# A change to a kernel

A Trainium2 kernel in raw Bass. Each change is traced through the code before it is run; then its result is given, and at the end why.

## The inputs

From the reference program:

~~~python
D_MODEL = 1024
BATCH = 1
SEQ = 1024
DEPTH = 1
DEC_BATCH = 8
DEC_SEQ = 4
PAST_LEN = 2048
PAGE_SIZE = 128
N_HEADS = 8
HEAD_DIM = 64
ATT_WIDTH = N_HEADS * HEAD_DIM
CONV_GROUPS = 8
CONV_GROUP_CH = 64
CONV_CH = CONV_GROUPS * CONV_GROUP_CH
CONV_WIDTH = 3
D_FF = 4 * D_MODEL
Q_BLOCK = 128
EPS = 1e-6
N_MOD = 6
SB_SCALE = 1.0 / math.sqrt(HEAD_DIM)
SB_BIAS_INIT = -8.0
IN_SPLITS = (ATT_WIDTH,) * 3 + (CONV_CH,) * 3 + (D_MODEL,) * 2
IN_WIDTH = sum(IN_SPLITS)
IN_OFFSETS = np.cumsum(IN_SPLITS)[:-1].tolist()
kernel_name = "stickbreak_shortconv_gated_hybrid_step"
_drawn_inputs = setup_inputs
def setup_inputs(seed: int = 0) -> dict:
    key = jax.random.key(seed)
    ks = jax.random.split(key, 24)
    n_pages = PAST_LEN // PAGE_SIZE
    n_used = DEC_BATCH * n_pages
    n_phys = n_used + max(1, n_used // 4)
    f32 = jnp.float32
    nrm = lambda k, s, scale: jax.random.normal(k, s, f32) * scale
    page_table = jax.random.permutation(ks[7], n_phys)[:n_used].reshape(DEC_BATCH, n_pages).astype(jnp.int32)
    return {
        "x_prompt": nrm(ks[0], (BATCH, SEQ, D_MODEL), 1.0),
        "x_sample": nrm(ks[1], (DEC_BATCH, DEC_SEQ, D_MODEL), 1.0),
        "c_prompt": nrm(ks[2], (BATCH, D_MODEL), 1.0),
        "c_sample": nrm(ks[3], (DEC_BATCH, D_MODEL), 1.0),
        "cache_k": nrm(ks[4], (DEPTH, n_phys, PAGE_SIZE, N_HEADS, HEAD_DIM), 1.0),
        "cache_v": nrm(ks[5], (DEPTH, n_phys, PAGE_SIZE, N_HEADS, HEAD_DIM), 1.0),
        "state_conv": nrm(ks[6], (DEPTH, DEC_BATCH, CONV_WIDTH - 1, CONV_CH), 1.0),
        "page_table": page_table,
        "rms_g1": 1.0 + nrm(ks[8], (DEPTH, D_MODEL), 0.02),
        "rms_g2": 1.0 + nrm(ks[9], (DEPTH, D_MODEL), 0.02),
        "w_ada": nrm(ks[10], (DEPTH, D_MODEL, N_MOD * D_MODEL), 0.2 * D_MODEL ** -0.5),
        "b_ada": nrm(ks[11], (DEPTH, N_MOD * D_MODEL), 0.01),
        "w_in": nrm(ks[12], (DEPTH, D_MODEL, IN_WIDTH), D_MODEL ** -0.5),
        "q_norm_g": 1.0 + nrm(ks[13], (DEPTH, HEAD_DIM), 0.02),
        "k_norm_g": 1.0 + nrm(ks[14], (DEPTH, HEAD_DIM), 0.02),
        "sb_bias": SB_BIAS_INIT + nrm(ks[22], (DEPTH, N_HEADS), 0.1),
        "conv_w": nrm(ks[15], (DEPTH, CONV_WIDTH, CONV_CH), CONV_WIDTH ** -0.5),
        "conv_b": nrm(ks[16], (DEPTH, CONV_CH), 0.01),
        "w_att_out": nrm(ks[17], (DEPTH, ATT_WIDTH, D_MODEL), ATT_WIDTH ** -0.5),
        "w_conv_out": nrm(ks[18], (DEPTH, CONV_CH, D_MODEL), CONV_CH ** -0.5),
        "w_o": nrm(ks[19], (DEPTH, D_MODEL, D_MODEL), D_MODEL ** -0.5),
        "w_mlp1": nrm(ks[20], (DEPTH, D_MODEL, D_FF), D_MODEL ** -0.5),
        "w_mlp2": nrm(ks[21], (DEPTH, D_FF, D_MODEL), D_FF ** -0.5),
    }
def setup_inputs(seed=0):
    import zlib
    import numpy as np
    out = dict(_drawn_inputs(seed))
    spreads = {}
    factors = {'cache_k': 8.0,
     'cache_v': 8.0,
     'rms_g2': 8.0,
     'b_ada': 2.856,
     'q_norm_g': 8.0,
     'k_norm_g': 2.93,
     'sb_bias': 8.0,
     'conv_b': 64.0,
     'w_att_out': 8.0,
     'state_conv': 5.905}
    for name, (base, spread) in spreads.items():
        noise = np.random.default_rng([zlib.crc32(name.encode()), seed]).standard_normal(out[name].shape)
        drawn = base * np.exp(spread * noise) if base else spread * noise
        out[name] = __import__('jax').numpy.asarray(drawn.astype(out[name].dtype))
    for name, factor in factors.items():
        out[name] = (out[name] * factor).astype(out[name].dtype)
    return out
~~~

## The kernel

This version passes the check below. Parts that the changes do not touch are left out, as marked.

~~~python
from contextlib import ExitStack
from collections import namedtuple
import numpy as np
import concourse.bass as bass
from concourse import mybir
F32 = mybir.dt.float32
F32R = mybir.dt.float32r
I32 = mybir.dt.int32
ALU = mybir.AluOpType
ACT = mybir.ActivationFunctionType
ds = bass.ds
P = 128
# ... lines 13 to 17 left out
T = SEQ + NS
NCH = 3
CH = T // NCH
LASTP = SEQ - 2 * CH
HD = 64
# ... lines 23 to 28 left out
DB = D // P
# ... lines 30 to 36 left out
SUB = T // 4
GRP = 4
# ... lines 39 to 58 left out
def by_blocks(blocks):
    return [(b, c) for b in blocks for c in range(NCH)]
# ... lines 61 to 82 left out
class Plan:
# ... lines 84 to 121 left out
    def add(self, kind, u, c, eng, banks):
        n = len(self.groups)
        both = banks if kind == "s" else (banks[(n - self.base) % len(banks)],)
        before = sorted({self.held[x] for x in both if x in self.held})
        self.groups.append(Group(kind, u, c, both[0], eng, self.counts[eng] + 1, before))
# ... lines 127 to 129 left out
        for x in u if isinstance(u, tuple) else (u,):
            self.end[x] = n + 1
    def start(self, name):
        self.base = len(self.groups)
        self.phase[name] = (self.base, dict(self.counts))
# ... lines 135 to 146 stand in the diff
            self.add("v", (8, 9, 10, 11), t, "a", a6)
        self.start("mix")
        for i in range(12):
            for c in range(NCH):
# ... lines 151 to 163 left out
        at = 0
# ... lines 165 to 179 left out
                    for c in range(NCH):
                        self.add("m2", self.m2_unit[p, d // 4], (p, d, c), "d", (at % 8,))
                        at += 1
                    self.half_end[self.half_at["m2", p, d // 4, d // 2 % 2]] = len(self.groups)
# ... lines 184 to 190 stand in the diff
GROUP_OF = {(x.kind, *x.c): n for n, x in enumerate(GROUPS) if x.kind in ("m1", "s", "m2")}
HALVES = PLAN.halves
BY_ACT = [*range(14, 42)]
def plain_unit(i):
# ... lines 195 to 259 left out
RAW = raw_order()
RAW_OF = {x: i for i, x in enumerate(RAW)}
NRAW = 3
# ... lines 263 to 273 left out
KV = kv_order()
KV_OF = {x[:2]: i for i, x in enumerate(KV)}
NKV = 3
# ... lines 277 to 291 left out
def program(nc, a):
    ctx = ExitStack()
    with ctx:
        here = [1152]
        def put(name, shape, dt, at=None):
            size = int(np.prod(shape[1:])) * 4
            if at is None:
                at = here[0]
                here[0] += (size + 31) // 32 * 32
            assert at + size <= 229344, (name, at + size)
            return nc.alloc_sbuf_tensor_at(name, shape, dt, offset=at)
# ... lines 303 to 313 left out
        gain1 = put("gain1", [P, 8], F32)
        tail = put("tail", [P, CB, 18], F32)
        pages = put("pages", [1, DEC_B * PAGES], I32)
        zero = put("zero", [P, 1], F32)
        eps = put("eps", [P, 1], F32)
        raw = [put(f"raw{s}", [P, 1024], F32) for s in range(NRAW)]
        wh = [put(f"wh{s}", [P, 1024], F32R) for s in (0, 1)]
        wl = [put(f"wl{s}", [P, 1024], F32R) for s in (0, 1)]
        act8_at = here[0]
        act8 = put("act8", [P, DB, T], F32)
        hid0 = here[0]
        hH = put("hH", [P, DB, T], F32R)
        hL = put("hL", [P, DB, T], F32R)
        W = here[0]
        top = [W]
        def inw(name, shape, dt, at=None):
# ... lines 330 to 332 left out
            return put(name, shape, dt, at=at)
# ... lines 334 to 337 left out
        at_at = top[0]
        AT = [inw(f"AT{s}", [P, 512], F32) for s in (0, 1)]
# ... lines 340 to 343 left out
        ring_at = top[0]
# ... lines 345 to 350 left out
        osel = inw("osel", [P, ATT], F32)
        xt = inw("xt", [P, DB, T], F32, at=W)
        wvH = inw("wvH", [P, DB, ATT], F32R, at=sets_at)
        wvL = inw("wvL", [P, DB, ATT], F32R, at=ring_at + 8192)
        rst = inw("rst", [P, T], F32, at=up_at)
# ... lines 356 to 363 stand in the diff
        qsqL = inw("qsqL", [P, 2, CH], F32R, at=gt_at + 8 * CH)
        oyH = inw("oyH", [P, DB, T], F32R, at=W)
        oyL = inw("oyL", [P, DB, T], F32R, at=W + 4 * DB * T)
        h2H = inw("h2H", [P, DB, T], F32R, at=W)
        h2L = inw("h2L", [P, DB, T], F32R, at=W + 4 * DB * T)
# ... lines 369 to 378 left out
        rel = [put(f"rel{s}", [P, CH], F32, at=tables_at + 4 * CH * s) for s in (0, 1)]
        rsq = [put("rsq0", [P, CH], F32, at=tables_at + 8 * CH), put("rsq1", [P, CH], F32, at=s3_at)]
        acc = (rel[0], rel[1], rsq[0])
        part = [put(f"part{n}", [P, 2, SUB], F32, at=tables_at + 8 * SUB * n if n < 2 else cT_at) for n in range(3)]
        y_samp = put("y_samp", [P, DB, NS], F32, at=ones_at)
        mixH = put("mixH", [P, DB, T], F32R, at=hid0)
        mixL = put("mixL", [P, DB, T], F32R, at=hid0 + 4 * DB * T)
        hidH = [put(f"hidH{s}", [P, 2, T], F32R, at=hid_at[s]) for s in (0, 1)]
        hidL = [put(f"hidL{s}", [P, 2, T], F32R, at=hid_at[s] + 8 * T) for s in (0, 1)]
        tH = [put(f"t{n + 1}H", [P, 4, HALF], F32R, at=hid0 + 16 * T * n) for n in range(3)]
        tL = [put(f"t{n + 1}L", [P, 4, HALF], F32R, at=hid0 + 16 * T * n + 8 * T) for n in range(3)]
        tH.append(h2H[:, 0:4, HALF:T])
        tL.append(h2L[:, 0:4, HALF:T])
        tu = [put(f"t{n + 1}u", [P, 4, HALF], F32, at=hid0 + 16 * T * n) for n in range(3)]
        tf = [put(f"t{n + 1}f", [P, 4, HALF], F32, at=hid0 + 16 * T * n + 8 * T) for n in range(3)]
        tu.append(put("t4u", [P, DB, T], F32, at=W)[:, 0:4, HALF:T])
        tf.append(put("t4f", [P, DB, T], F32, at=W + 4 * DB * T)[:, 0:4, HALF:T])
        psum = ctx.enter_context(nc.psum_tensor("psum", [P, 8, 512], F32))
        bank = [psum[:, b, :] for b in range(8)]
        sz_ps, ada_ps, st_ps, o_ps = bank[2][:, 0:P], bank[3][:, 0:P], bank[4][:, 0:P], bank[6][:, 0:P]
        O_ps, g_ps = bank[7], bank[7][:, 0:64]
        def sm(name, lo=0, hi=None):
            b, e = SMALL[name]
            return small[:, b + lo:e if hi is None else b + hi]
# ... lines 403 to 408 left out
        S = {n: ctx.enter_context(nc.semaphore(n)) for n in """
            small_in tables_in x_in0 x_in1 x_in2 x_in3 x_in4 x_in5 x_in6 x_in7 consts raw_in0 raw_in1 raw_in2 split pool_step wv_done
            ada_in0 ada_in1 ada_in2 ada_in3 ada_in4 ada_in5 ada_in6 ada_in7 ada_in8 ada_in9 ada_in10 ada_in11 ada_in12
            ada_in13 ada_in14 ada_in15 squares_added csig c_ready split_high gain_ready squares_in_acc ada_copied ada_turned conv_first squares rms_done rstd dense_done bank_dve bank_act dve_step act_step
            ada_done mods_done scaled h_hi h_lo h_sample head_ready qk_sq qk_sq_hi qk_sq_lo qk_sum qk_rs qk_ready kout vout
            z_done beta_done scan_done a_done at_done at_out0 at_out1 av_done o_out
# ... lines 415 to 420 left out
        def chunk(c):
            return slice(c * CH, (c + 1) * CH)
        samp = slice(SEQ, T)
        first_cols = (slice(0, 2 * CH), slice(2 * CH, SEQ))
        QK_N = 24
# ... lines 426 to 435 left out
        def source_of(i, n=512):
# ... lines 437 to 440 left out
            return raw[RAW_OF["dense", x.u] % NRAW][:, at:at + n]
        def quarter(which, n, half):
            return (h2H, h2L)[which][:, 4 * n:4 * n + 4, HALF * half:HALF * half + HALF]
# ... lines 444 to 448 left out
        def _(sp):
            sp.dma_start(small[:, :], a["small"]).then_inc(S["small_in"], 16)
            def load_raw(i):
                kind, n = RAW[i]
                if i >= NRAW:
                    before, m = RAW[i - NRAW]
                    if before == "dense":
                        sp.wait_ge(S["split"], splits_of(m))
                    else:
                        sp.wait_ge(S["ada_done"], ADA_NTH[m] + 1)
                unit = PLAN.where[n] if kind == "dense" else W_ADA + n
                sp.dma_start(raw[i % NRAW][:, :], a["weights"][unit]).then_inc(S[f"raw_in{i % NRAW}"], 16)
            def load_kv(i):
                kind, m, _ = KV[i]
                g, j = ITEMS[m]
                if i >= NKV:
                    before, mm, _ = KV[i - NKV]
                    sp.wait_ge(S["s_z"] if before == "k" else S["s_av"], mm + 1)
                elif i > 0:
                    sp.wait_ge(S["dense_done"], MIX0)
                else:
                    sp.wait_ge(S["ada_done"], 16)
# ... lines 471 to 477 left out
            for b in range(DB):
                sp.dma_start(xt[:, b, :], a["xT"][:, b, :]).then_inc(S[f"x_in{b}"], 16)
            order = load_order()
            load_raw(0)
# ... lines 482 to 490 stand in the diff
                    load_kv(i)
                else:
                    load_raw(i)
            done = max(i for _, which, i in order if not which) + 1
# ... lines 495 to 515 left out
            for u in range(PLAN.merge0, PLAN.mlp0):
# ... lines 517 to 528 left out
                i = RAW_OF["dense", u]
                if i + NRAW >= done:
                    load_raw(i + NRAW)
            for i in range(RAW_OF["dense", PLAN.mlp0 - 1] + NRAW + 1, len(RAW)):
                load_raw(i)
# ... lines 534 to 540 left out
        def _(pool):
            steps = [0]
            def mark(inst):
                inst.then_inc(S["pool_step"], 1)
                steps[0] += 1
            mark(pool.memset(zero[:, :], 0.0))
# ... lines 547 to 549 left out
            pool.wait_ge(S["pool_step"], steps[0])
            pool.sem_inc(S["consts"], 1)
            def split(u):
                i = RAW_OF["dense", u]
# ... lines 554 to 557 left out
                src = raw[i % NRAW]
                if u in BY_ACT:
                    pool.wait_ge(S["split_high"], BY_ACT.index(u) + 1)
                else:
                    mark(pool.tensor_tensor(wh[u % 2][:, :], src[:, :], zero[:, 0:1].to_broadcast([P, 1024]), ALU.add))
                    pool.wait_ge(S["pool_step"], steps[0])
                pool.tensor_tensor(wl[u % 2][:, :], src[:, :], wh[u % 2][:, :].bitcast(F32), ALU.subtract)\
                    .then_inc(S["split"], 1)
            def split_v(u):
                i = RAW_OF["dense", u]
                n = slice((u - 8) * P, (u - 7) * P)
                pool.wait_ge(S["h_lo"], 2 * DB)
                pool.wait_ge(S["h_sample"], 1)
                pool.wait_ge(S[f"raw_in{i % NRAW}"], 16 * (i // NRAW + 1))
                src = raw[i % NRAW][:, :].rearrange("p (k n) -> p k n", k=DB)
# ... lines 573 to 579 stand in the diff
            def weights_a(k):
                st = STEPS[k]
                for h in (0, 1):
                    x = 2 * k + h
                    b = beta[x % 4]
# ... lines 585 to 592 left out
            split(12)
            split(13)
            ends = {PLAN.free_at(u): u for u in range(14, 42)}
            for k in range(TICKS):
                if k < NSTEP:
                    weights_a(k)
                if k in DENSE_A and DENSE_A[k] + 1 in ends:
                    split(ends[DENSE_A[k] + 1])
                if k in ITEM_AT:
                    sample_a(ITEM_AT[k])
                if k in DENSE_B and DENSE_B[k] + 1 in ends:
                    split(ends[DENSE_B[k] + 1])
            for u in range(42, PLAN.mlp0):
                split(u)
            def weight_sums(p):
                u, v = PLAN.m1_unit[p, 0], PLAN.m1_unit[p, 1]
                i, j = RAW_OF["dense", u], RAW_OF["dense", v]
                a11, a12 = raw[i % NRAW][:, 0:512], raw[i % NRAW][:, 512:1024]
                a21, a22 = raw[j % NRAW][:, 0:512], raw[j % NRAW][:, 512:1024]
                first = PLAN.half_at["s", p, 0]
                pool.wait_ge(S[f"raw_in{j % NRAW}"], 16 * (j // NRAW + 1))
                if p > PLAIN:
                    pool.wait_ge(S["split"], PLAN.mlp0 + PLAN.half_at["s", p - 1, 4] + 1)
                else:
                    pool.wait_ge(S["hid_lo"], tiles_before(PLAIN))
                mark(pool.tensor_tensor(s3[:, :], a11, a21, ALU.subtract))
                pool.wait_ge(S["pool_step"], steps[0])
                mark(pool.tensor_tensor(a21, a21, a22, ALU.add))
                pool.wait_ge(S["pool_step"], steps[0])
                pool.wait_ge(S["split"], PLAN.mlp0 + first + 2)
                mark(pool.tensor_tensor(a11, a21, a11, ALU.subtract))
                pool.wait_ge(S["pool_step"], steps[0])
                pool.tensor_tensor(a12, a12, a11, ALU.subtract).then_inc(S["weight_sums"], 1)
                pool.wait_ge(S["weight_sums"], p - PLAIN + 1)
            for i, half in enumerate(HALVES):
                if half.what == "S2":
                    weight_sums(half.pair)
                if plain_unit(i):
                    if half.what == 0:
                        pool.wait_ge(S["split_high"], len(BY_ACT) + i + 2)
                        x, xl = wh[i // 2 % 2][:, :], wl[i // 2 % 2][:, :]
                        pool.tensor_tensor(xl, source_of(i, 1024), x.bitcast(F32), ALU.subtract).then_inc(S["split"], 2)
# ... lines 635 to 637 left out
                pool.tensor_tensor(xl, source_of(i), x.bitcast(F32), ALU.subtract).then_inc(S["split"], 1)
        @block.tensor
        def _(pe):
            pe.wait_ge(S["consts"], 1)
            def release(g):
                for eng, at in GROUPS[g].before:
                    pe.wait_ge(S["bank_dve"] if eng == "d" else S["bank_act"], at)
            def three(out, triples, within=None, ready=None):
                n, end = 0, 3 * len(triples) - 1
                for xh, xl, yh, yl in triples:
                    if ready:
                        ready(n // 3)
                    for x, y in ((xh, yh), (xl, yh), (xh, yl)):
                        mm = pe.matmul(out, x, y, start=n == 0, stop=n == end)
                        n += 1
                    if within:
                        within(n // 3 - 1)
# ... lines 655 to 660 stand in the diff
                pe.wait_ge(S["split"], u + 1)
                release(g)
                three(bank[GROUPS[g].bank][:, 0:CH],
                      [(*wcols(u, kt), src_h[:, kt, chunk(c)], src_l[:, kt, chunk(c)]) for kt in kts], within)\
                    .then_inc(S["dense_done"], 1)
            def ada(m, out):
# ... lines 667 to 670 left out
                else:
                    i = RAW_OF["ada", m]
                    pe.wait_ge(S[f"raw_in{i % NRAW}"], 16 * (i // NRAW + 1))
                    src = raw[i % NRAW]
                for kt in range(DB):
                    at = 32 * (kt % 4)
                    mm = pe.matmul(out[at:at + 32, :], cT[:, kt, :], src[:, kt * P:(kt + 1) * P],
                                   start=kt < 4, stop=kt >= 4, tile_position=(0, at))
                mm.then_inc(S["ada_done"], 1)
            for b in range(0, DB, 2):
                pe.wait_ge(S["squares_added"], b // 2 + 1)
                for c in range(NCH):
                    mm = pe.matmul(bank[c][:, 0:CH], ones[:, :], sqx[b][:, chunk(c)], start=b == 0, stop=b == DB - 2)
                    if b == DB - 2:
                        mm.then_inc(S["rms_done"], 1)
            pe.wait_ge(S["c_ready"], 1)
            def first_units(kt, groups):
                pe.wait_ge(S["h_lo"], 2 * kt + 1)
                for g in groups:
                    u, c = GROUPS[g].u, GROUPS[g].c
                    out = bank[GROUPS[g].bank][:, 0:CH]
                    x, xl = wcols(u, kt)
                    pe.matmul(out, x, hH[:, kt, chunk(c)], start=kt == 0, stop=False)
                    pe.matmul(out, xl, hH[:, kt, chunk(c)], start=False, stop=False)
                    mm = pe.matmul(out, x, hL[:, kt, chunk(c)], start=False, stop=kt == DB - 1)
                    if kt == DB - 1:
# ... lines 697 to 719 stand in the diff
            def head_sums(g):
                pe.wait_ge(S["qk_sq_lo"], g + 1)
                if g >= 2:
                    pe.wait_ge(S["qk_rs"], g - 1)
# ... lines 724 to 730 stand in the diff
                if g >= 6:
                    head_sums(g - 6)
            pe.wait_ge(S["split"], 12)
            for t in range(9):
# ... lines 735 to 737 left out
                three(bank[GROUPS[g].bank][0:rows, :],
                      [(hH[:, kt, t * P:t * P + rows], hL[:, kt, t * P:t * P + rows], wvH[:, kt, :], wvL[:, kt, :])
                       for kt in range(DB)]).then_inc(S["dense_done"], 1)
                if t < 6:
                    head_sums(QK_N - 6 + t)
            pe.wait_ge(S["qk_ready"], QK_N)
            pe.wait_ge(S["bank_dve"], evictions("mix", "d"))
            pe.wait_ge(S["bank_act"], evictions("mix", "a"))
            def scores(k):
                st = STEPS[k]
                for h in (0, 1):
# ... lines 749 to 753 left out
                    if h == 1 and k - 1 in ADA_AT:
                        pe.wait_ge(S["ada_copied"], ADA_NTH[ADA_AT[k - 1]] - 7)
                    if h == 1 and k - 1 in ADA_TURN_AT:
                        pe.wait_ge(S["mods_done"], ADA_NTH[ADA_TURN_AT[k - 1]] + 1)
                    at = P * st.i + 512 * st.c
                    pe.matmul(bank[2 + h][:, 0:st.n], act8[half, st.p, P * st.i:P * st.i + P],
                              act8[half, NPAIR + st.p, at:at + st.n], start=True, stop=True).then_inc(S["z_done"], 1)
            def turn(k):
                st = STEPS[k]
                for h in (0, 1):
# ... lines 764 to 769 left out
                    for j in range(st.n // P):
                        mm = pe.transpose(bank[4 + h][:, j * P:(j + 1) * P], beta[x % 4][:, 1 + j * P:1 + (j + 1) * P], ident)
                    mm.then_inc(S["at_done"], 1)
            def values(k):
# ... lines 774 to 778 left out
                for j in range(st.n // P):
                    for h in (0, 1):
                        head = slice((2 * st.p + h) * HD, (2 * st.p + h + 1) * HD)
                        mm = pe.matmul(o_ps[HD * h:HD * h + HD, :], vsb[:, st.i + 4 * st.c + j, head], AT[h][:, j * P:(j + 1) * P],
                                       start=st.c == 0 and j == 0, stop=st.final and j == st.n // P - 1)
                        if j == st.n // P - 1:
                            mm.then_inc(S["av_done"], 1)
            def ada_turn(m, out):
                n = ADA_NTH[m]
                pe.wait_ge(S["ada_copied"], n - 7)
                pe.matmul(out[:, 0:9], ada_y[n % 2][:, :], sm("sel9"), start=True, stop=True).then_inc(S["ada_turned"], 1)
            def sample_scores(m, k):
# ... lines 791 to 800 left out
                for p in range(NPAIR):
                    for s in range(GRP):
                        keys = act8[:, NPAIR + p, samp] if j < 0 else ring[i % NKV][:, s, p * P:(p + 1) * P]
                        mm = pe.matmul(sz_ps[32 * s:32 * s + 32, 0:n], qb[:, GRP * g + s, 32 * p:32 * p + 32], keys,
                                       start=p == 0, stop=p == NPAIR - 1, tile_position=(0, 32 * s))
                mm.then_inc(S["s_z"], 1)
# ... lines 807 to 814 left out
            def sample_values(m):
# ... lines 816 to 824 left out
                for s in range(GRP):
                    mm = pe.matmul(O_ps[32 * s:32 * s + 32, :], sAT[m % 2][:, 32 * s:32 * s + 32], ring[i % NKV][:, s, :],
                                   start=False, stop=j == PAGES - 1, tile_position=(0, 32 * s))
                mm.then_inc(S["s_av"], 1)
            def gather(g):
# ... lines 830 to 832 left out
                for p in range(NPAIR):
                    mm = pe.matmul(g_ps[:, 16 * p:16 * p + 16], osel[:, p * P:(p + 1) * P], tb("selG"), start=True, stop=True)
                mm.then_inc(S["s_g"], 1)
            for k in range(TICKS):
# ... lines 837 to 849 left out
                if k in DENSE_B:
                    dense(DENSE_B[k], hH, hL)
                if k in ADA_AT:
                    pe.wait_ge(S["mods_done"], ADA_NTH[ADA_AT[k]])
# ... lines 854 to 863 left out
            for g in range(MERGE0, WO0):
# ... lines 865 to 867 left out
                dense(g, oyH, oyL, kts=range(4) if GROUPS[g].kind == "ya" else range(4, 8))
            def rms2(c, b):
# ... lines 870 to 874 left out
                pe.matmul(bank[5 + c][:, 0:CH], ones[:, :], acc[c][:, :] if b == 5 else sq[SQ_NTH[n] % 2][:, :],
# ... lines 876 to 878 left out
            def sums_within(n):
                return lambda kt: rms2(*sums_at[n, kt]) if (n, kt) in sums_at else None
            pe.wait_ge(S["s_o"], 2)
            for n in range(QK_N):
                if n < 6:
                    pe.wait_ge(S["mix_lo"], 20 + 2 * WO_ORDER[n][1])
                dense(WO0 + n, mixH, mixL, within=sums_within(n))
            def split_done(i):
                pe.wait_ge(S["split"], PLAN.mlp0 + i + 1)
            def m1(g):
                p, q, c = GROUPS[g].c
                i = PLAN.half_at["m1", p, q, 0]
                def ready(kt):
                    pe.wait_ge(S["h2_lo"], DB * c + (c == NCH - 1) + kt + 1)
                split_done(i + 1)
                release(g)
                three(bank[GROUPS[g].bank][:, 0:CH],
                      [(*wcols(i // 2, kt), h2H[:, kt, chunk(c)], h2L[:, kt, chunk(c)]) for kt in range(DB)],
                      sums_within(24 + g - MLP0) if g < MLP0 + 2 else None, ready if p == 0 and q == 0 else None)\
                    .then_inc(S["dense_done"], 1)
            def tokens(name):
                if name[0] == "T":
                    n = int(name[1]) - 1
                    return tH[n], tL[n]
                n, half = int(name[1]) - 1, int(name[2]) - 1
                return quarter(0, n, half), quarter(1, n, half)
            def winograd(g):
# ... lines 906 to 912 left out
                for t in (0, 1):
                    cols = slice(SUB * t, SUB * t + SUB)
                    mm = three(bank[GROUPS[g].bank + t][:, 0:SUB],
                               [(w[:, kt * P:kt * P + P], wlow[:, kt * P:kt * P + P], y[:, kt, cols], yl[:, kt, cols]) for kt in range(4)])
                mm.then_inc(S["dense_done"], 1)
            def m2(g):
# ... lines 919 to 925 left out
                three(bank[GROUPS[g].bank][:, 0:CH],
                      [(w[:, 256 * kt + P * (d % 2):256 * kt + P * (d % 2) + P], wlow[:, 256 * kt + P * (d % 2):256 * kt + P * (d % 2) + P],
                        hidH[p % 2][:, kt, chunk(c)], hidL[p % 2][:, kt, chunk(c)]) for kt in (0, 1)]).then_inc(S["dense_done"], 1)
# ... lines 929 to 936 left out
        def _(act):
            steps = [0]
            def mark(inst):
                inst.then_inc(S["act_step"], 1)
                steps[0] += 1
            def own():
                act.wait_ge(S["act_step"], steps[0])
# ... lines 944 to 946 left out
            act.activation(cT[:, :, 0:9], sm("cT").rearrange("p (k c) -> p k c", k=DB), ACT.Sigmoid).then_inc(S["csig"], 1)
# ... lines 948 to 951 left out
            def first_inverse(c):
                act.wait_ge(S["rms_done"], c + 1)
                mark(act.activation(rst[:, chunk(c)], bank[c][:, 0:CH], ACT.Ln, scale=1.0 / D, bias=eps[:, :]))
                own()
                act.activation(rst[:, chunk(c)], rst[:, chunk(c)], ACT.Exp, scale=-0.5).then_inc(S["rstd"], 1)
            def pair_copy(b):
                act.wait_ge(S["ada_done"], 2 * b + 2)
                if b >= 2:
                    act.wait_ge(S["ada_turned"], b - 1)
                act.activation(pair[b % 2][:, :, :].rearrange("p a n -> p (a n)"), bank[6 + b % 2][:, 0:2 * P], ACT.Copy)\
# ... lines 962 to 968 stand in the diff
            def first_hi(b, x):
                cols = first_cols[x]
                act.wait_ge(S["scaled"], 2 * b + x + 1)
                act.activation(hH[:, b, cols], xt[:, b, cols], ACT.Identity, bias=mods[:, b, 0:1]).then_inc(S["h_hi"], 1)
            first_inverse(0)
# ... lines 974 to 977 left out
            for b in range(DB):
                first_modulations(b)
                act.wait_ge(S["mods_done"], 2 * b + 2)
# ... lines 981 to 988 left out
            def square_qk(g):
# ... lines 990 to 992 left out
                act.activation(qsq[g % 2][:, :], act8[:, block_of(g), chunk(GROUPS[g].c)], ACT.Square).then_inc(S["qk_sq"], 1)
# ... lines 994 to 997 left out
            def inverse_qk(g):
# ... lines 999 to 1001 left out
                mark(act.activation(qrs[g % 2][:, :], bank[6 + g % 2][:, 0:CH], ACT.Ln, scale=1.0 / HD, bias=eps[:, :]))
# ... lines 1003 to 1009 left out
            for t in range(9):
# ... lines 1011 to 1013 left out
                act.activation(vsb[0:rows, t, :], bank[GROUPS[g].bank][0:rows, :], ACT.Copy).then_inc(S["bank_act"], 1)
# ... lines 1015 to 1019 left out
            act.wait_ge(S["qk_ready"], QK_N)
# ... lines 1021 to 1025 left out
            def probability(k):
                st = STEPS[k]
                for h in (0, 1):
# ... lines 1029 to 1032 left out
                    act.activation(beta[x % 4][:, 1:st.n + 1], bank[2 + h][:, 0:st.n], ACT.Sigmoid,
                                   bias=sm("bias8", 2 * st.p + h, 2 * st.p + h + 1), scale=SCALE).then_inc(S["beta_done"], 1)
            def turned(k):
# ... lines 1036 to 1039 left out
                act.activation(AT[1][:, 0:n], bank[5][:, 0:n], ACT.Copy).then_inc(S["at_out1"], 1)
# ... lines 1041 to 1049 left out
            def split_high(g):
                if g + 1 in ends:
# ... lines 1052 to 1055 left out
                    act.activation(wh[u % 2][:, :], raw[i % NRAW][:, :], ACT.Copy).then_inc(S["split_high"], 1)
# ... lines 1057 to 1064 left out
            def evict(g, k):
                kind, u, c = GROUPS[g].kind, GROUPS[g].u, GROUPS[g].c
                ps = bank[GROUPS[g].bank][:, 0:CH]
                if kind == "hc":
                    act.wait_ge(S["dense_done"], g + 1)
                    act.activation(gt[0][:, chunk(c)], ps, ACT.Copy).then_inc(S["bank_act"], 1)
                elif kind == "gate":
# ... lines 1072 to 1077 left out
                    act.activation(gt[n % 2][:, chunk(c)], ps, ACT.Sigmoid).then_inc(S["bank_act"], 1)
# ... lines 1079 to 1091 left out
            def split_hi(c):
                act.wait_ge(S["o_out"], 8 * NPAIR)
                act.wait_ge(S["s_o"], 2)
                act.activation(oyH[:, 0:NPAIR, chunk(c)], act8[:, 0:NPAIR, chunk(c)], ACT.Copy).then_inc(S["split_hi"], 1)
                act.wait_ge(S["yc_in"], 16 * CB)
                act.activation(oyH[:, NPAIR:DB, chunk(c)], act8[:, NPAIR:DB, chunk(c)], ACT.Copy).then_inc(S["split_hi"], 1)
# ... lines 1098 to 1122 left out
            for n, (b, c) in enumerate(MERGE_ORDER):
                act.wait_ge(S["mix_add"], n + 1)
                act.activation(mixH[:, MERGE_BLOCKS[b], chunk(c)], gate_place(b, 0)[:, chunk(c)], ACT.Copy).then_inc(S["mix_hi"], 1)
            def square2(n):
# ... lines 1127 to 1136 left out
                act.activation(out[:, :], act8[:, b, chunk(c)], ACT.Square).then_inc(S["squares2"], 1)
            def inverse2(c):
# ... lines 1139 to 1141 left out
                act.activation(rst2[:, chunk(c)], rst2[:, chunk(c)], ACT.Exp, scale=-0.5).then_inc(S["rstd2"], 1)
            seen = [0]
            def second_hi(c, blocks):
                for b in blocks:
                    seen[0] += 1
                    act.wait_ge(S["scaled2"], seen[0])
                    if b is None:
                        act.activation(h2H[:, :, samp], hs2[:, :, :], ACT.Copy).then_inc(S["h2_hi"], 1)
# ... lines 1150 to 1156 left out
            def half_high(g):
                for i in freed.get(g, ()):
# ... lines 1159 to 1167 left out
                    if x.what in ("S1", "S2", "S3", "S4"):
                        act.wait_ge(S["weight_sums"], x.pair - PLAIN + 1)
# ... lines 1170 to 1193 left out
            def plain(g, x):
# ... lines 1195 to 1198 left out
                act.activation(rel[x % 2][:, :], bank[GROUPS[g].bank][:, 0:CH], ACT.Relu).then_inc(S["bank_act"], 1)
                act.wait_ge(S["bank_act"], GROUPS[g].at)
                act.activation(hidH[p % 2][:, q, chunk(c)], rel[x % 2][:, :], ACT.Square).then_inc(S["hid_hi"], 1)
# ... lines 1202 to 1225 left out
        def _(dve):
            steps = [0]
            ts, tt, stt, cp = dve.tensor_scalar, dve.tensor_tensor, dve.scalar_tensor_tensor, dve.tensor_copy
            def mark(inst):
                inst.then_inc(S["dve_step"], 1)
                steps[0] += 1
            def own():
                dve.wait_ge(S["dve_step"], steps[0])
# ... lines 1234 to 1241 left out
            tt(cT[:, :, 0:9], sm("cT").rearrange("p (k c) -> p k c", k=DB), cT[:, :, 0:9], ALU.mult).then_inc(S["c_ready"], 1)
            stt(gain1[:, :], sm("b_ada", 8, 16), 1.0, sm("g1"), ALU.add, ALU.mult).then_inc(S["gain_ready"], 1)
# ... lines 1244 to 1248 left out
            for u in (0, 1):
# ... lines 1250 to 1252 left out
                tt(wl[u][:, :], raw[u][:, :], f(wh[u][:, :]), ALU.subtract).then_inc(S["split"], 1)
            def ada_copy(m, ps):
                n = ADA_NTH[m]
                dve.wait_ge(S["ada_done"], n + 1)
                dve.wait_ge(S["ada_turned"], max(n - 9, 8))
                cp(ada_y[n % 2][:, :], ps).then_inc(S["ada_copied"], 1)
            def modulation(m, ps):
                dve.wait_ge(S["ada_turned"], ADA_NTH[m] - 7)
                if 32 <= m < 40:
                    ts(mods[:, m, :], ps, b1[:, m - 32:m - 31], sm("g2", m - 32, m - 31), ALU.add, ALU.mult)\
                        .then_inc(S["mods_done"], 1)
                else:
                    ts(mods[:, m, :], ps, sm("b_ada", m, m + 1), None, ALU.add).then_inc(S["mods_done"], 1)
            def first_lo(b):
                dve.wait_ge(S["mods_done"], 2 * b + 2)
# ... lines 1268 to 1272 left out
            for b in range(DB):
                dve.wait_ge(S["mods_done"], 2 * b + 1)
# ... lines 1275 to 1287 left out
            tt(hL[:, :, samp], hs[:, :, :], f(hH[:, :, samp]), ALU.subtract).then_inc(S["h_sample"], 1)
            def qk_block(g):
                return act8[:, GROUPS[g].u // 2 + NPAIR * (GROUPS[g].u % 2), chunk(GROUPS[g].c)]
            def normalise(g):
                dve.wait_ge(S["qk_rs"], g + 1)
                x = qk_block(g)
                stt(x, x, sm("gk" if GROUPS[g].u % 2 else "gq"), qrs[g % 2][:, :], ALU.mult, ALU.mult).then_inc(S["qk_ready"], 1)
            def low_square(g):
                dve.wait_ge(S["qk_sq_hi"], g + 1)
                tt(qsqL[:, g % 2, :], qsq[g % 2][:, :], f(qsqH[:, g % 2, :]), ALU.subtract).then_inc(S["qk_sq_lo"], 1)
            dve.wait_ge(S["tables_in"], 32)
            cp(head_r[:, :], tb("headones")).then_inc(S["head_ready"], 1)
            for g in range(QK_N + 4):
                if g < QK_N:
                    dve.wait_ge(S["dense_done"], g + 1)
                    cp(qk_block(g), bank[GROUPS[g].bank][:, 0:CH]).then_inc(S["bank_dve"], 1)
# ... lines 1304 to 1310 left out
            dve.wait_ge(S["qk_ready"], QK_N)
# ... lines 1312 to 1326 left out
            def keep_and_scan(k):
# ... lines 1328 to 1332 left out
                for h in (0, 1):
                    x = 2 * k + h
                    b = kb[x % 4][:, 0:st.n + 1]
                    dve.wait_ge(S["dve_step"], steps[0] - 1 + h)
# ... lines 1337 to 1358 left out
            def turned(k):
# ... lines 1360 to 1363 left out
                cp(AT[0][:, 0:n], bank[4][:, 0:n]).then_inc(S["at_out0"], 1)
# ... lines 1365 to 1377 left out
            def sample_out(g):
# ... lines 1379 to 1381 left out
                tt(osel[:, :].rearrange("p (h d) -> p h d", h=NH), O_ps[:, :].rearrange("p (h d) -> p h d", h=NH),
                   tb("headrow").unsqueeze(2).to_broadcast([P, NH, HD]), ALU.mult).then_inc(S["s_osel"], 1)
# ... lines 1384 to 1403 left out
            def evict(g):
# ... lines 1405 to 1407 left out
                if kind == "C":
                    dve.wait_ge(S["dense_done"], g + 1)
                    dve.wait_ge(S["bank_act"], GROUPS[g - NCH].at)
                    if c < NCH - 1:
                        tt(up[:, chunk(c)], ps, gt[0][:, chunk(c)], ALU.mult).then_inc(S["bank_dve"], 1)
# ... lines 1413 to 1417 left out
                elif kind == "B":
# ... lines 1419 to 1423 left out
                    tt(gt[1][:, chunk(c)], ps, gt[1][:, chunk(c)], ALU.mult).then_inc(S["bank_dve"], 1)
# ... lines 1425 to 1459 left out
            def merged(n):
# ... lines 1461 to 1465 left out
                for part in (0, 1):
# ... lines 1467 to 1469 left out
                    tt(x, bank[GROUPS[g].bank][:, 0:CH], x, ALU.mult).then_inc(S["bank_dve"], 1)
                dve.wait_ge(S["bank_dve"], GROUPS[MERGE0 + 2 * n + 1].at)
                x = gate_place(b, 0)[:, chunk(c)]
                tt(x, x, gate_place(b, 1)[:, chunk(c)], ALU.add).then_inc(S["mix_add"], 1)
# ... lines 1474 to 1484 left out
            def gated_add(g, col, b, c, before, done=None):
                ps = bank[GROUPS[g].bank]
                dve.wait_ge(S["dense_done"], g + 1)
                dve.wait_ge(S["bank_dve"], before)
# ... lines 1489 to 1512 left out
            def second_lo(c, b, n):
# ... lines 1514 to 1516 left out
                stt(h2L[:, b, cols], sc[(DB * c + b) % 3][:, 0:n], mods[:, 24 + b, 0:1], f(h2H[:, b, cols]),
                    ALU.add, ALU.subtract).then_inc(S["h2_lo"], 1)
# ... lines 1519 to 1524 left out
            def second_norm(c, meanwhile):
# ... lines 1526 to 1529 left out
                if c == 2:
# ... lines 1531 to 1540 left out
                    tt(h2L[:, :, samp], hs2[:, :, :], f(h2H[:, :, samp]), ALU.subtract).then_inc(S["h2_lo"], 1)
# ... lines 1542 to 1577 left out
            def tile_lo(p, j):
# ... lines 1579 to 1581 left out
                tt(hid_tile(hidL, p, j), part[TILES[j].at][:, :, :], f(hid_tile(hidH, p, j)), ALU.subtract).then_inc(S["hid_lo"], 1)
# ... lines 1583 to 1636 left out
            def token_sums(step):
# ... lines 1638 to 1651 left out
                elif step == 5:
                    own()
                    dve.wait_ge(S["t_hi"], 1)
                    tt(tL[0][:, :, :], tf[0][:, :, :], f(tH[0][:, :, :]), ALU.subtract).then_inc(S["t_lo"], 1)
# ... lines 1656 to 1662 left out
                elif step == 9:
                    dve.wait_ge(S["t_hi"], 2)
                    dve.wait_ge(S["t_sum"], 2)
                    tt(tL[1][:, :, :], tf[1][:, :, :], f(tH[1][:, :, :]), ALU.subtract).then_inc(S["t_lo"], 1)
                elif step == 10:
                    dve.wait_ge(S["t_hi"], 3)
                    dve.wait_ge(S["t_sum"], 3)
                    tt(tL[2][:, :, :], tf[2][:, :, :], f(tH[2][:, :, :]), ALU.subtract).then_inc(S["t_lo"], 1)
# ... lines 1671 to 1679 left out
                else:
                    dve.wait_ge(S["t_hi"], 4)
                    dve.wait_ge(S["t_sum"], 4)
                    tt(tL[3], tf[3], f(tH[3]), ALU.subtract).then_inc(S["t_lo"], 1)
# ... lines 1684 to 1778 left out
~~~

## The check

Each version is built for the chip and then run in the instruction-level simulator with its race detector on. The run must end, and the outputs must be finite and agree with the reference within bounds. A version can fail by a data race, a semaphore race, a deadlock, NaN or inf, wrong values, a read of memory that it has not written, or a refusal by the build. The simulator fills memory that was never written with NaN and refuses most reads of bytes that still belong to an earlier tile.

## Change 1, to the kernel above

~~~diff
--- before.py
+++ after.py
@@ -135,12 +135,12 @@
     def build(self):
         self.start("qk")
         a6 = (0, 1, 2, 3, 4, 5)
-        for u, c in by_blocks((0, 1)):
+        for u, c in by_blocks((0, 1, 2)):
             if c < 2:
                 self.add("qk", u, c, "d", a6)
-        for u in (0, 1):
+        for u in (1, 0, 2):
             self.add("qk", u, 2, "d", a6)
-        for u, c in by_blocks(range(2, 8)):
+        for u, c in by_blocks(range(3, 8)):
             self.add("qk", u, c, "d", a6)
         self.start("v")
         for t in range(9):
@@ -184,7 +184,7 @@
     def half_free(self, i):
         return self.half_end[i - 4] if i >= 4 else self.end[self.mlp0 - 2 + i // 2]
     def free_at(self, u):
-        before = u - 6 if u in (12, 13) else u - 2
+        before = u - 6 if u in (12, 13) else 0 if u == 4 else u - 2
         return self.end[before] if before >= 0 else 0
 PLAN = Plan()
 GROUPS = PLAN.groups
@@ -356,8 +356,9 @@
         hs = inw("hs", [P, DB, NS], F32, at=gt_at)
         pair = [inw(f"pair{s}", [P, 2, P], F32, at=gt_at + 1024 * (s + 1)) for s in (0, 1)]
         sqx = [put(f"sqx{b}", [P, T], F32, at=hid0 + 4 * T * (DB + b)) for b in range(DB)]
-        pre_at = [act8_at + 4 * T * b for b in range(DB)] + [at_at, at_at + 4096] + [ring_at + 4096 * b for b in range(6)]
+        pre_at = [act8_at + 4 * T * b for b in (7, 6, 0, 1, 2, 3, 4, 5)] + [at_at, at_at + 4096] + [ring_at + 4096 * b for b in range(6)]
         pre = [put(f"pre{n}", [P, 1024], F32, at=at) for n, at in enumerate(pre_at)]
+        wxH, wxL = put("wxH", [P, 1024], F32R, at=pre_at[0]), put("wxL", [P, 1024], F32R, at=pre_at[1])
         qsq = [inw(f"qsq{s}", [P, CH], F32, at=at_at + 1408 * s) for s in (0, 1)]
         qrs = [inw(f"qrs{s}", [P, CH], F32, at=at_at + 1408 * (2 + s)) for s in (0, 1)]
         qsqH = inw("qsqH", [P, 2, CH], F32R, at=gt_at)
@@ -482,9 +483,11 @@
             load_raw(1)
             for n, m in enumerate(ADA_FIRST):
                 sp.dma_start(pre[n][:, :], a["weights"][W_ADA + m]).then_inc(S[f"ada_in{n}"], 16)
+                if n == 1:
+                    load_raw(2)
             sp.dma_start(tables[:, :], a["tables"]).then_inc(S["tables_in"], 16)
             sp.dma_start(pages[:, :], a["pages"]).then_inc(S["tables_in"], 16)
-            for i in range(2, RAW_OF["dense", 14]):
+            for i in range(3, RAW_OF["dense", 14]):
                 load_raw(i)
             for _, which, i in order:
                 if which:
@@ -573,7 +576,13 @@
                 mark(pool.tensor_tensor(wvH[:, :, n], src, zero[:, 0:1].unsqueeze(2).to_broadcast([P, DB, P]), ALU.add))
                 pool.wait_ge(S["pool_step"], steps[0])
                 pool.tensor_tensor(wvL[:, :, n], src, wvH[:, :, n].bitcast(F32), ALU.subtract).then_inc(S["split"], 1)
-            for u in range(2, 8):
+            pool.wait_ge(S["ada_done"], 2)
+            pool.wait_ge(S["raw_in2"], 16)
+            mark(pool.tensor_tensor(wxH[:, :], raw[2][:, :], zero[:, 0:1].to_broadcast([P, 1024]), ALU.add))
+            pool.wait_ge(S["pool_step"], steps[0])
+            pool.wait_ge(S["split"], 2)
+            pool.tensor_tensor(wxL[:, :], raw[2][:, :], wxH[:, :].bitcast(F32), ALU.subtract).then_inc(S["split"], 1)
+            for u in range(3, 8):
                 split(u)
             for u in range(8, 12):
                 split_v(u)
@@ -655,6 +664,8 @@
                 return mm
             def wcols(u, kt, lo=0, width=P):
                 at = kt * width + lo
+                if u == 2:
+                    return wxH[:, at:at + P], wxL[:, at:at + P]
                 return wh[u % 2][:, at:at + P], wl[u % 2][:, at:at + P]
             def dense(g, src_h, src_l, kts=range(DB), within=None):
                 u, c = GROUPS[g].u, GROUPS[g].c
@@ -697,23 +708,21 @@
                         mm.then_inc(S["dense_done"], 1)
             for kt in range(DB + 2):
                 if kt == 2:
-                    pe.wait_ge(S["split"], 2)
+                    pe.wait_ge(S["split"], 3)
                     pe.wait_ge(S["rstd"], NCH)
                 if kt >= 2:
-                    first_units(kt - 2, (0, 1))
+                    first_units(kt - 2, (0, 1, 2))
                 if kt < DB:
                     if kt >= 2:
-                        pe.wait_ge(S["ada_copied"], kt - 1)
+                        pe.wait_ge(S["mods_done"], 2 * kt - 2)
                     for x, m in enumerate((kt, DB + kt)):
                         ada(m, bank[6 + kt % 2][:, P * x:P * x + P])
                 if kt >= 2:
-                    first_units(kt - 2, (2, 3))
+                    first_units(kt - 2, (3, 4, 5))
                 if kt < DB:
                     pe.wait_ge(S["ada_copied"], kt + 1)
-                    if kt >= 2:
-                        pe.wait_ge(S["mods_done"], 2 * kt - 2)
                     for x in (0, 1):
-                        mm = pe.matmul(bank[4 + kt % 2][:, 16 * x:16 * x + 9], pair[kt % 2][:, x, :], sm("sel9"), start=True, stop=True)
+                        mm = pe.matmul(bank[6 + kt % 2][:, 256 + 16 * x:256 + 16 * x + 9], pair[kt % 2][:, x, :], sm("sel9"), start=True, stop=True)
                     mm.then_inc(S["ada_turned"], 1)
             pe.wait_ge(S["h_sample"], 1)
             pe.wait_ge(S["mods_done"], 16)
@@ -724,7 +733,7 @@
                 pe.matmul(bank[6 + g % 2][:, 0:CH], head_r[:, :], qsqH[:, g % 2, :], start=True, stop=False)
                 pe.matmul(bank[6 + g % 2][:, 0:CH], head_r[:, :], qsqL[:, g % 2, :], start=False, stop=True)\
                     .then_inc(S["qk_sum"], 1)
-            for g in range(4, QK_N):
+            for g in range(6, QK_N):
                 dense(g, hH, hL)
                 if g == 6:
                     pe.wait_ge(S["head_ready"], 1)
@@ -962,7 +971,7 @@
                     .then_inc(S["ada_copied"], 1)
             def first_modulations(b):
                 act.wait_ge(S["ada_turned"], b + 1)
-                turned = bank[4 + b % 2]
+                turned = bank[6 + b % 2][:, 256:288]
                 act.activation(mods[:, DB + b, :], turned[:, 16:25], ACT.Identity, scale=sm("g1", b, b + 1), bias=gain1[:, b:b + 1])\
                     .then_inc(S["mods_done"], 1)
                 act.activation(mods[:, b, :], turned[:, 0:9], ACT.Identity, bias=sm("b_ada", b, b + 1)).then_inc(S["mods_done"], 1)
~~~

### Trace

1. The hunks, in order.
- `build`: the first six qk groups become units 0, 1, 2 with c<2, then units 1, 0, 2 with c=2, then units 3 to 7.
- `free_at`: unit 4 now depends on unit 0.
- SBUF: `pre_at` starts with act8 blocks 7 and 6. `wxH`/`wxL` (F32R) alias `pre[0]`/`pre[1]`.
- SP: `load_raw(2)` moves after the second `pre` load, and the later range starts at 3.
- Pool: `split(2)` becomes an explicit split into `wxH`/`wxL`.
- PE `wcols`: `u == 2` returns the wx pair.
- PE prologue: waits for split 3, uses groups (0,1,2) and (3,4,5), waits on `mods_done` before `ada`, and turns into banks 6/7, columns 256 up. The dense loop starts at 6.
- ACT: `turned` reads the new columns.

2. Group numbers and banks. Groups 0 to 5 are u0c0, u0c1, u1c0, u1c1, u2c0, u2c1 on banks 0 to 5. Groups 6, 7, 8 are u1c2, u0c2, u2c2 on banks 0, 1, 2. Group 9 is u3c0 on bank 3, and group 23 is u7c2 on bank 5. The count is 6+3+15 = 24 = `QK_N`. `dense_done` rises in order: at kt=9 `first_units(7, (0,1,2))` gives 1 to 3, the other call gives 4 to 6, and `dense(6)` gives 7. DVE's wait for `g + 1` agrees.

3. Slot reuse. Unit 3 writes `wh[1]`, and `free_at(3)` = end[1] = 7, after group 6. Unit 4 writes `wh[0]`, whose last reader is group 7, and end[0] = 8. Unit 5 waits for end[3] and unit 12 for end[6]. The new order of ends covers both `wh` slots.

4. Is wx written over data still needed? `pre[0]` and `pre[1]` belong to the first two entries of `ADA_FIRST`, whose definition is left out. PE issues `ada(0)` and `ada(8)` first, so the natural order is 0, 8, 1, 9. Pool waits `ada_done` 2 before its writes, and matmuls complete in program order, so the readers are finished. `raw_in2` 16 covers the source. The `pool_step` wait separates the wxH write from the subtract that reads it.

5. Is `split` ordered? DVE gives increments 1 and 2. Pool waits `split` 2 before issuing the subtract that gives 3. PE waits 3 before reading wx. `load_raw(2)` has i<NRAW, so it needs no wait. `raw[2]` is reloaded only after its split. Both hold.

6. When do act8 blocks 6 and 7 get qk output? The block is u//2 + 4*(u%2): unit 5 goes to block 6 from group 12, unit 7 to block 7 from group 18. DVE waits `dense_done` 13 for the first of these, and the last qk reader of wx is group 8 (`dense_done` 9). Block 0 is written after `dense_done` 1, which PE reaches after all sixteen `ada` calls, so `pre[2]` is dead too.

7. Banks 6 and 7 in the prologue. At kt=0, ada writes bank 6 columns 0:256, PE waits `ada_copied` 1, then the turn writes columns 256:265 and 272:281. At kt=2, PE waits `mods_done` 2, meaning both reads of bank 6 for b=0 are over, then `ada` writes bank 6. At kt=7 it waits 12, which covers b=5 on bank 7. The turn's start=True clears bits over the bank, but both ada groups are finished and data stay, as the Trainium skill's PSUM page says. The removed `ada_copied` kt-1 wait is implied: mods of kt-2 need its turn, which waited for its copy. After the loop `mods_done` 16 precedes `head_sums`.

8. Can the earlier `mods_done` wait deadlock? At kt, `first_units(kt - 2, ...)` already needs `h_lo`, and `first_lo(b)` waits `mods_done` 2b+2 = 2kt-2. The same value was required before `ada(kt)` already, so no cycle is added.

9. Banks 0 to 5 with rms. rms uses banks 0 to 2, and `rstd` 3 is awaited before the first unit matmul. Banks 4 and 5 no longer carry the turn. Six accumulations sit in six banks. `dense(6)` releases bank 0 through `bank_dve` 1. `h_sample` is awaited before all c=2 groups.

10. Who else calls `wcols`? `dense` passes real unit numbers, so only unit 2 takes the new branch there. `m1` passes something else: `(*wcols(i // 2, kt), ...)` with `i = PLAN.half_at["m1", p, q, 0]`. That is a half index divided by two, formerly used only for its parity. Each q takes two halves: i=0 for (0,0) gives 0, i=2 for (0,1) gives 1, both `wh`. A half i=4 belonging to m1 gives `i // 2` = 2 and now takes `wxH`/`wxL`.

11. Does m1 have i=4? The build lines for the MLP and the value of `PLAIN` are left out. Printed signs point to more than one plain pair: `m1` tests `p == 0 and q == 0`, `plain` writes `hidH[p % 2]`, and `weight_sums` waits `tiles_before(PLAIN)`. Two `hidH` slots suggest m1 of pair 1 is queued ahead of m2 of pair 0, which puts (1,0) at i=4. With one plain pair, or m2 of pair 0 in between, the branch is never met. This cannot be settled from the printed lines.

12. Consequence if i=4 is m1(1,0). Pool puts that unit's low half through `wl[i // 2 % 2]`, slot 0, while PE reads act8 blocks 7 and 6. By then act8 holds the residual stream (`square2` squares `act8[:, b, chunk(c)]`). The weights would be 1024 finite activation columns, so 128 hidden units are wrong in all tokens. The memory is written and finite, so neither G nor E arises. The residual updates precede `h2`, so they are ordered before these reads. Whether later m2 updates of blocks 6 and 7 could overlap the reads is not visible.

13. Weighing. The prologue rearrangement closes everywhere: the riskiest access there is Pool's write of `wxH` over `pre[0]`, closed by `pool.wait_ge(S["ada_done"], 2)`. The one open fault is the literal `u == 2` in a helper that `m1` calls with `i // 2`. The indications favour a second plain pair at half 4, so finite wrong outputs are the likelier forecast, with a pass remaining possible if `PLAIN` is 1.

Verdict before the run: it gives wrong values (chance of passing: 42 in 100).

### Result

The version read memory that it had not written, or went out of bounds.

~~~text
RuntimeError: Attempt to read data for sbuf tensor wxH_130 (id: 87) accessed memory that's potentially conflicting with
  - act8_70 (line 302, 
~~~

## Trying a fix

Steps 10 to 12 found it: the message, cut after "(line 302,", names a read of `wxH_130` on bytes `act8_70` holds. That fits `m1` passing half index 4 as `i // 2` = 2, which needs only slot parity. Step 12 wrongly excluded a memory refusal.

~~~diff
--- before.py
+++ after.py
@@ -903,5 +903,5 @@
                 release(g)
                 three(bank[GROUPS[g].bank][:, 0:CH],
-                      [(*wcols(i // 2, kt), h2H[:, kt, chunk(c)], h2L[:, kt, chunk(c)]) for kt in range(DB)],
+                      [(*wcols(i // 2 % 2, kt), h2H[:, kt, chunk(c)], h2L[:, kt, chunk(c)]) for kt in range(DB)],
                       sums_within(24 + g - MLP0) if g < MLP0 + 2 else None, ready if p == 0 and q == 0 else None)\
                     .then_inc(S["dense_done"], 1)
~~~

`i // 2 % 2` is 0 or 1, so `m1` can no longer take the `u == 2` branch, and it selects the same `wh`/`wl` slot as before the change. `dense` and `first_units` still pass real unit numbers, so unit 2 keeps `wxH`/`wxL`. No wait, count or byte of space moves. What remains is a fault hidden by the stop, such as one in the left-out `raw_order` or `ADA_FIRST`; a pass is likelier. Chance of passing: 86 in 100.

The patched version passed the check.

The pass confirms that `m1` was the reader and that its argument had reached 2; that the index was 4 rests on left-out lines, as the try's "fits" half admits. The patch cures the fault, adds no order and gives up nothing of the change: dense unit 2 keeps `wxH`/`wxL`. The printed lines show no other caller to mend. The patched version was not run on a chip.

## Why change 1 failed

The check decides the case: it refuses most reads through one tensor of bytes that belong to another, this matmul's read of `wxH` among them, however finite they are. Before the change `wcols` reduced its argument itself with `wh[u % 2]`, so a halved half index was harmless. By the code a chip would be harmed too: it would multiply by activations instead of MLP weights.

The trace in hindsight. Steps 10 and 11 reached the cause. Step 12 chose the wrong symptom: "The memory is written and finite, so neither G nor E arises." It asked whether the bytes were written and overlooked under which tensor. The read is refused before any output can be compared, so wrong values could not come first. Step 13 and the verdict carried the same wrong symptom into the forecast.

Step 6 also miscounts. Unit 5 starts at group 15 and unit 7 at group 21, not 12 and 18, so the first wait is `dense_done` 16, not 13. Its conclusion stands, since the last qk reader of wx is group 8.

Step 13 kept a pass open if the branch was never met; the result and the passing patch together show that it was met.

To carry over. When a helper gains a branch on a literal index, check every caller for what its argument means and what range it takes. If the branch returns an aliased tensor, ask under which name its bytes were last written, because the check refuses most reads under another name even when the bytes are finite.
